# A change to a kernel

A Trainium2 kernel in raw Bass. Each change is traced through the code before it is run; then its result is given, and at the end why.

## The inputs

From the reference program:

~~~python
D_MODEL = 1024
BATCH = 1
SEQ = 256
DEPTH = 1
EPS = 1e-6
CONV_WIDTH = 4
N_BRANCHES = 3
GMLP_WIDTH = D_MODEL
GMLP_GROUPS = 8
GMLP_GROUP_DIM = GMLP_WIDTH // GMLP_GROUPS
GMLP_CHUNK = 128
LRU_WIDTH = D_MODEL
LRU_HEADS = 8
LRU_HEAD_DIM = LRU_WIDTH // LRU_HEADS
LRU_C = 8.0
SSD_WIDTH = D_MODEL
SSD_HEAD_DIM = 64
SSD_HEADS = SSD_WIDTH // SSD_HEAD_DIM
SSD_GROUPS = 4
SSD_HEADS_PER_GROUP = SSD_HEADS // SSD_GROUPS
SSD_STATE = 128
SSD_CHUNK = 128
SSD_CONV_DIM = SSD_WIDTH + 2 * SSD_GROUPS * SSD_STATE
MLP_HIDDEN = 4 * D_MODEL
GMLP_IN = 2 * GMLP_WIDTH
LRU_IN = 2 * LRU_WIDTH
SSD_IN = SSD_WIDTH + SSD_CONV_DIM + SSD_HEADS
GATE_IN = N_BRANCHES * D_MODEL
D_IN = GMLP_IN + LRU_IN + SSD_IN + GATE_IN
SPLIT_POINTS = (GMLP_IN,
                GMLP_IN + LRU_IN,
                GMLP_IN + LRU_IN + SSD_WIDTH,
                GMLP_IN + LRU_IN + SSD_WIDTH + SSD_CONV_DIM,
                GMLP_IN + LRU_IN + SSD_IN)
HEAD_DIM = 64
ATT_HEADS = 8
D_FF = 2816
def setup_inputs(seed=0):
    out = dict(first_inputs(seed))
    for name, value in second_inputs(seed + 1).items():
        if name != "x":
            out[name + "_2"] = value
    return out
def setup_inputs(seed=0):
    import zlib
    import numpy as np
    out = dict(_drawn_inputs(seed))
    spreads = {}
    factors = {'lru_b_r': 8.0,
     'lru_b_i': 6.653,
     'rwkv_w2_2': 2.798,
     'rwkv_k_k_2': 2.768,
     'rwkv_lnx_w_2': 3.679,
     'rwkv_lnx_b_2': 22.2,
     'ffn2_post_g_2': 3.543,
     'attn_out_g_2': 2.824,
     'rwkv_r_k_2': 2.892}
    for name, (base, spread) in spreads.items():
        noise = np.random.default_rng([zlib.crc32(name.encode()), seed]).standard_normal(out[name].shape)
        drawn = base * np.exp(spread * noise) if base else spread * noise
        out[name] = __import__('jax').numpy.asarray(drawn.astype(out[name].dtype))
    for name, factor in factors.items():
        out[name] = (out[name] * factor).astype(out[name].dtype)
    return out
~~~

## The kernel

This version passes the check below. Parts that the changes do not touch are left out, as marked.

~~~python
from contextlib import ExitStack
import numpy as np
import concourse.bass as bass
from concourse import mybir
F32 = mybir.dt.float32
F32R = mybir.dt.float32r
BF16 = mybir.dt.bfloat16
ALU = mybir.AluOpType
ACT = mybir.ActivationFunctionType
AX_X = mybir.AxisListType.X
P = 128
T = 256
D = 1024
KB = D // P
CH = 128
NCH = T // CH
RING = 4
WRING = 6
# ... lines 19 to 29 left out
FF2 = 22
HIDDEN = 32
LEAD = 2
RWKV_ORDER = (12, 13, 14, 4, 5, 6, 7, 0, 1, 2, 3, 8, 9, 10, 11)
# ... lines 34 to 46 left out
NCOLS = _n
class Segment:
    def __init__(self, name, dram, first, n, start, slot, operand, kt, lead):
        self.name, self.dram, self.first, self.n = name, dram, first, n
        self.start, self.slot, self.operand, self.kt, self.lead = start, slot, operand, kt, lead
class Mixed:
    def __init__(self, name, operand, hidden, order):
        self.name, self.operand, self.hidden, self.order = name, operand, hidden, order
        self.tile, self.slot = {}, {}
# ... lines 56 to 62 stand in the diff
    def __init__(self):
        self.segs, self.mixed, self.tiles, self.rings, self.before = {}, {}, [], [], []
        self.last, self.turn = {}, 0
    def tile(self, dram, index, blocks):
        self.tiles.append((dram, index, blocks * P))
    def ring(self, ring):
        self.before.append(self.last.get(ring))
        self.last[ring] = len(self.rings)
        self.rings.append(ring)
    def product(self, led=None):
        if led is None:
            self.ring(("slot", self.turn % RING))
            self.turn += 1
        else:
            self.ring(("bank", led))
    def phase(self):
        self.last, self.turn = {}, 1
    def seg(self, name, dram, first, n, operand, kt=KB, lead=0, by_token=False, order=None):
        self.segs[name] = Segment(name, dram, first, n, len(self.tiles), len(self.rings), operand, kt, lead)
        for i in range(n):
            self.tile(dram, first + (order[i] if order else i), kt)
            if not by_token:
                self.product(i if i < lead else None)
    def mix(self, name, operand, hidden, order, dram):
        m = self.mixed[name] = Mixed(name, operand, hidden, order)
        self.phase()
        for at_, (kind, j) in enumerate(order):
# ... lines 90 to 92 left out
            if kind != "down":
                self.product(at_ if at_ < LEAD else None)
def mlp_order():
    order = [("up", 0), ("up", 1)]
    for j in range(HIDDEN):
        if j + 2 < HIDDEN:
            order.append(("up", j + 2))
        order.append(("down", j))
    return order
def ffn_order():
    order = [(kind, j) for j in (0, 1) for kind in ("gate", "up")]
    for j in range(FF2):
        if j + 2 < FF2:
            order += [("gate", j + 2), ("up", j + 2)]
        order.append(("down", j))
    return order
def plan():
# ... lines 110 to 123 left out
    p.mix("mlp", "hn_mlp", "mlp_hid", mlp_order(),
          lambda kind, j: ("w_mlp_up", j) if kind == "up" else ("w_mlp_down", j))
    def ffn(name):
        p.mix(name, f"hn_{name}", f"{name}_hid", ffn_order(),
              lambda kind, j: (f"{name}_down", j) if kind == "down" else (f"{name}_gu", 2 * j + (kind == "up")))
    ffn("ffn1")
    p.phase()
    p.seg("rwkv_in", "w_in_2", 12, 15, "hn_mix", lead=LEAD, order=RWKV_ORDER)
    p.seg("qkv", "w_in_2", 0, 12, "hn_mix")
    p.seg("out_2", "w_out_2", 0, 8, "y_mix", by_token=True)
    ffn("ffn2")
    return p
OPERANDS = [("hn", 8, "A"), ("y_c", 8, "B0"), ("y_a", 8, "B1"), ("y_b", 8, "B0"), ("merged", 8, "A"),
# ... lines 137 to 143 stand in the diff
def tiles(n):
    return ((i, i % RING, i // RING) for i in range(n))
def at(eng, i, size=1):
    return bass.ds(i * size, size)
class Steps:
    def __init__(self, eng, sem):
        self.eng, self.sem, self.n = eng, sem, 0
    def do(self, ins):
        ins.then_inc(self.sem, 1)
        self.n += 1
    def settle(self, back=0):
        self.eng.wait_ge(self.sem, self.n - back)
SMALL_EVENTS = (
    "x_in x_half consts_in late_in lru_w_in step_v step_a sq rms_mm rms_sqrt hi_ready lo_ready tiles_used evacuated "
    "act_out op_ready zeroed taps ssd_silu conv_done dt_mm dt_scaled sp_z sp_act dt_made "
# ... lines 159 to 162 left out
    "hid_t hid_hi acc_done tok_ev tok_sq tok_sd turned op_hi inv_h inv_wide mean_h h_root gains_in x_gained "
# ... lines 164 to 170 left out
def allocate(nc, ctx):
# ... lines 172 to 176 left out
    k.raw = sb("raw_ring", [P, WRING, TILE])
    k.wlo = nc.alloc_sbuf_tensor_at("weight_lo", [P, WRING, TILE], F32R, offset=raw_at)
    k.whi = sb("weight_hi", [P, WRING, TILE], F32R)
# ... lines 180 to 185 left out
    k.rs = sb("rs", [P, T])
# ... lines 187 to 190 left out
    k.wdt = sb("dt_weight", [P, KB, 16])
    k.wdt_hi = sb("dt_weight_hi", [P, KB, 16], F32R)
    k.wdt_lo = sb("dt_weight_lo", [P, KB, 16], F32R)
    k.pre = sb("pre", [P, RING, T])
    k.small = sb("small", [P, 640])
    arena_floats = 22592
    arena_at = -(-nc.sbuf_base // 32) * 32
    k.arena = sb("arena", [P, arena_floats + 6 * KB * T])
    k.operand = {}
    for n, name in enumerate(("A", "B0", "B1")):
        off = arena_at + 4 * (arena_floats + 2 * n * KB * T)
# ... lines 202 to 207 stand in the diff
    k.decay_bank = k.bank[0:2] + k.slots[0:2]
    k.lane = [k.bank[0:3], [k.bank[3]] + k.slots[0:2]]
    k.chain_bank, k.y_bank = k.slots[2], k.slots[3]
    k.score_bank, k.prob_bank = k.chain_bank, k.y_bank
    k.turn_bank = [k.bank[2], k.slots[1]]
    k.landed = [ctx.enter_context(nc.semaphore(f"landed{i}")) for i in range(WRING)]
    k.s = {name: ctx.enter_context(nc.semaphore(name)) for name in SMALL_EVENTS}
    k.plan = plan()
    k.segs, k.mixed = k.plan.segs, k.plan.mixed
    k.total = len(k.plan.tiles)
    k.widths = [w for _, _, w in k.plan.tiles]
    k.product = [(k.slots if where == "slot" else k.bank)[i] for where, i in k.plan.rings]
    k.before = k.plan.before
    k.made, n = {}, 0
    for name, blocks, buf in OPERANDS:
        k.made[name] = Operand(n, blocks, k.operand[buf])
        n += blocks
    uses = {g.operand: g.start + g.n for g in k.segs.values()}
    for m in k.mixed.values():
        uses[m.operand] = max(t for (kind, _), t in m.tile.items() if kind != "down") + 1
        uses[m.hidden] = max(t for (kind, _), t in m.tile.items() if kind == "down") + 1
# ... lines 229 to 231 left out
    for name, _, buf in OPERANDS:
        k.made[name].free = last_use.get(buf, 0)
        last_use[buf] = uses[name]
    k.act_before, k.act_after, n = {}, {}, 0
    for name, blocks in ACT_SEGMENTS:
        k.act_before[name], n = n, n + blocks
        k.act_after[name] = n
    def region(start, blocks, width=T):
        return k.arena[:, start:start + blocks * width].rearrange("p (b t) -> p b t", b=blocks)
# ... lines 241 to 278 left out
    k.hid = k.v
# ... lines 280 to 314 left out
    k.xs, k.sa, k.st = units(0), units(512), units(2048)
# ... lines 316 to 361 left out
def sync_program(k, sp, a, out):
    sp.dma_start(k.x[:, 0:4, :], a["x"][:, 0:4, :]).then_inc(k.s["x_in"], 16)
    for t, (dram, index, w) in enumerate(k.plan.tiles):
        slot = t % WRING
        if t == 1:
            sp.dma_start(k.x[:, 4:8, :], a["x"][:, 4:8, :]).then_inc(k.s["x_half"], 16)
        if t >= WRING:
            sp.wait_ge(k.s["tiles_used"], t - WRING + 1)
        sp.dma_start(k.raw[:, slot, 0:w], a[dram][index, :, 0:w]).then_inc(k.landed[slot], 16)
    for i, (m, half) in enumerate(BY_TOKENS):
        cols = slice(512 * half, 512 * half + 512)
# ... lines 373 to 375 left out
def gpsimd_program(k, pool):
    def low_parts(first, last):
        for t in range(first, last):
            slot, w = t % WRING, k.widths[t]
            pool.wait_ge(k.s["hi_ready"], t + 1)
            for part in (slice(0, w // 2), slice(w // 2, w)):
                last = k.nc.gpsimd.tensor_tensor(k.wlo[:, slot, part], k.raw[:, slot, part],
                                                 k.whi[:, slot, part].bitcast(F32), ALU.subtract)
# ... lines 384 to 388 left out
    pool.wait_ge(k.s["decay_exp"], 1)
    pool.wait_ge(k.s["bonus_mm"], 1)
    b_ = k.cbaq[:, 1].rearrange("p d b t -> p (d b) t")
    k.nc.gpsimd.tensor_tensor(b_, k.ia, k.en, ALU.mult).then_inc(k.s["cb_made"], 1)
    pool.wait_ge(k.s["cbaq_made"], 2)
    low_parts(before_rwkv, k.total)
def block_product(k, ps, slot, op, b, blocks):
    n = slice(b * P, (b + 1) * P)
    mm, w_hi, w_lo = k.nc.tensor.matmul, k.whi[:, slot, n], k.wlo[:, slot, n]
# ... lines 398 to 419 stand in the diff
    op = k.made[seg.operand]
    if seg.lead:
        leading(k, pe, seg.start, seg.slot, op, seg.kt)
    for i in range(seg.lead, seg.n):
        tile_product(k, pe, seg.start + i, seg.slot + i, op, seg.kt, first=i == 0)
        if after:
            after(i)
BY_TOKENS = ((0, 0), (0, 1), (1, 0), (1, 1))
# ... lines 428 to 432 left out
def token_product(k, pe, t, op, j, n, order, ready=None):
    mm, slot, b = k.nc.tensor.matmul, t % WRING, j % KB
# ... lines 435 to 439 left out
    for m, half in order:
        tok = slice(m * P, (m + 1) * P)
        hi, lo = op.hi[:, b, tok], op.lo[:, b, tok]
        ps, cols = k.bank[2 * m + half][:], slice(512 * half, 512 * half + 512)
        mm(ps, hi, k.whi[:, slot, cols], start=j == 0, stop=False)
        mm(ps, lo, k.whi[:, slot, cols], start=False, stop=False)
        last = mm(ps, hi, k.wlo[:, slot, cols], start=False, stop=j == n - 1)
        if j == n - 1 and (m, half) != (1, 1):
            last.then_inc(k.s["acc_done"], 1)
    if order[-1] == (1, 1):
        last.then_inc(k.s["tiles_used"], 1)
def turn(k, pe, p, src, slots_used):
    pe.wait_ge(k.s["evacuated"], slots_used)
# ... lines 453 to 460 left out
def turn_stream(k, pe, p, slots_used, natural=False):
    pe.wait_ge(k.s["evacuated"], slots_used)
    for m, first, last in ((0, 0, KB), (1, 0, KB // 2), (1, KB // 2, KB)):
# ... lines 464 to 469 left out
def column_sums(k, src, blocks, bank, weights=None):
    for b in range(blocks):
        last = k.nc.tensor.matmul(bank, (weights or k.ones)[:], src[:, b, :], start=b == 0, stop=b == blocks - 1)
    return last
def tensor_program(k, pe):
    s, mm, c = k.s, k.nc.tensor.matmul, Small(k)
    pe.wait_ge(s["consts_in"], 16 * CONST_DMAS)
    norms = [0]
    def rms_sum(norm, b, src):
        pe.wait_ge(s["sq"], KB * norm + b + 1)
        last = mm(k.bank[0][:, 0:T], k.ones[:], src[:, b, :], start=b == 0, stop=b == KB - 1)
# ... lines 481 to 489 left out
        dense(k, pe, name, after=after)
# ... lines 491 to 498 left out
        last = mm(ps, k.wdt_lo[:, b, :], op.hi[:, b, :], start=False, stop=b == KB - 1)
# ... lines 500 to 532 left out
    def ssd_inputs(i):
        if i == 1:
            pe.wait_ge(s["dt_made"], 2)
            mm(k.bank[1][:, 0:32], k.tri[:], c.adt, start=True, stop=True)
            mm(k.bank[1][:, 32:64], k.ones[:], c.adt, start=True, stop=True).then_inc(s["dt_mm"], 1)
# ... lines 538 to 569 left out
    pe.wait_ge(s["evacuated"], k.segs["u"].start + 8)
# ... lines 571 to 591 left out
    pe.wait_ge(s["act_out"], k.act_after["v"])
# ... lines 593 to 606 left out
    def mix(n):
        if n >= 2:
            pe.wait_ge(s["op_ready"], k.made["y_a"].base + 2 * n - 2)
        for g in (2 * n, 2 * n + 1):
            for ch in range(NCH):
                last = mm(k.bank[n % 2][:, (g % 2) * T + ch * P:(g % 2) * T + (ch + 1) * P],
# ... lines 613 to 632 left out
    def recurrent_gates(b):
# ... lines 634 to 638 left out
        mm(k.bank[2 + b % 2][:, 0:T], k.wr[:, b, :], k.xb[:, b, :], start=True, stop=True)
        mm(k.bank[2 + b % 2][:, T:512], k.wi[:, b, :], k.xb[:, b, :], start=True, stop=True).then_inc(s["ri_mm"], 1)
# ... lines 641 to 648 left out
    def token_major(name, order):
        seg = k.segs[name]
        for b in range(seg.n - 2):
            token_product(k, pe, seg.start + b, k.made[seg.operand], b, seg.n, order)
        last_rows(seg.start + seg.n - 2, k.made[seg.operand], seg.n, order)
    scales = [0]
    def stream_scale(natural=False):
        scales[0] += 1
        pe.wait_ge(s["inv_h"], scales[0])
        for m in range(2):
            last = mm(token_half(k.bank[2][:, 0:T], m, natural), c.x_inv[:, m:m + 1].to_broadcast([P, P]), k.ident[:],
                      start=True, stop=True)
        last.then_inc(s["inv_wide"], 1)
    def mixed(name, order, scale_behind=None):
        m = k.mixed[name]
# ... lines 664 to 670 stand in the diff
                if j == 0:
                    pe.wait_ge(s["evacuated"], m.slot[first] + LEAD)
                if j < n - 2:
                    token_product(k, pe, t, hid, j, n, order)
# ... lines 675 to 681 stand in the diff
    token_major("out", BY_FEATURES)
    turn(k, pe, OUT_P, k.x_tok, slots_before("mlp"))
    mixed("mlp", BY_FEATURES)
    turn(k, pe, MLP_P, k.x_tok, slots_before("ffn1"))
    mixed("ffn1", BY_TOKENS, 4)
    turn_stream(k, pe, FFN1_P, k.segs["rwkv_in"].slot, True)
    s4 = k.slots
    def lora(which, src, banks, half=None):
        rows = slice(0, P) if half is None else slice(64 * half, 64 * half + 64)
        for b in range(AB):
            last = mm(banks[b // 2][:, (b % 2) * T:(b % 2 + 1) * T], k.lora[rows, which, b * P:(b + 1) * P],
                      src[rows, :], start=True, stop=True)
        return last
    def by_head(out, lhs, rhs, start=True, stop=True):
        for rows in (slice(0, HD), slice(HD, P)):
            last = mm(out[rows], lhs[rows], rhs[rows], start=start, stop=stop)
        return last
    def behind_rwkv(i):
        if i == LEAD:
            stream_scale(True)
        if i == 6:
            pe.wait_ge(s["rope_in"], 64)
            pe.wait_ge(s["lora_in"], 1)
            pe.wait_ge(s["evacuated"], k.segs["rwkv_in"].slot + LEAD)
            lora(0, k.us[:, 12, :], k.bank[0:2], 0)
            lora(0, k.us[:, 12, :], k.bank[2:4], 1).then_inc(s["lora_mm"], 1)
        if i == 9:
            pe.wait_ge(s["lora_sig"], 8)
            pe.wait_ge(s["evacuated"], k.segs["rwkv_in"].slot + 2)
# ... lines 711 to 714 left out
    def turn_pairs(pairs):
        for n in pairs:
            for b in (2 * n, 2 * n + 1):
                last = mm(k.bank[n][:, (b % 2) * T:(b % 2 + 1) * T], k.pre[:, 2, 0:P], k.qkv[:, b, :],
                          start=True, stop=True)
            last.then_inc(s["rope_mm"], 1)
    def behind_qkv(i):
        if i == 0:
            pe.wait_ge(s["lora_sig"], 16)
            pe.wait_ge(s["kk_norm"], 1)
            for ch in range(NCH):
                for b in range(AB):
                    last = mm(k.bank[0][:, 8 * ch + 2 * b:8 * ch + 2 * b + 2], k.kk_sq[:, b, ch * P:(ch + 1) * P],
# ... lines 728 to 740 left out
        if i == 5:
            pe.wait_ge(s["g_ev"], 1)
            pe.wait_ge(s["evacuated"], k.segs["rwkv_in"].slot + 15)
# ... lines 744 to 748 left out
        if i == 7:
            pe.wait_ge(s["v_tok_ev"], 2)
            pe.wait_ge(s["bonus_in"], 1)
            for b in range(AB):
                last = mm(k.bank[2 + b // 2][:, (b % 2) * T:(b % 2 + 1) * T], k.blk[:], k.bonus[:, b, :],
                          start=True, stop=True)
            last.then_inc(s["bonus_mm"], 1)
        if i == 8:
            pe.wait_ge(s["evacuated"], k.segs["qkv"].slot + 8)
# ... lines 758 to 763 left out
    pe.wait_ge(s["evacuated"], k.segs["qkv"].slot + 12)
# ... lines 765 to 826 left out
    def heads(bank, u, lhs, rhs, start=True, stop=True, shared=False):
# ... lines 828 to 994 left out
def vector_evacuate(k, v, name, write, first=0, last=None):
    seg = k.segs[name]
    last = seg.n if last is None else last
    for i, j, q in tiles(last - first):
        n = seg.slot + first + i
        v.wait_ge(k.s["tiles_used"], i + (seg.start + first + 1))
        write(i + first, n, j, q, k.product[n][:, 0:T])
def vector_to_scalar(k, v, name, first=0, last=None):
    base = k.act_before[name]
    def write(i, t, j, q, product):
        if base or i >= RING:
            v.wait_ge(k.s["act_out"], i + (base - RING + 1))
        k.nc.vector.tensor_tensor(k.pre[:, (base + first + j) % RING, :], product, k.rs[:],
                                  ALU.mult).then_inc(k.s["evacuated"], 1)
    vector_evacuate(k, v, name, write, first, last)
def make_operand(k, v, steps, name, first, src, scalar=None):
    op = k.made[name]
    if op.free:
        v.wait_ge(k.s["tiles_used"], op.free)
    n = len(src)
    for b in range(n + 1):
        if b < n:
            hi = op.hi[:, first + b, :]
# ... lines 1018 to 1021 left out
        if b > 0:
            steps.settle(1 if b < n else 0)
            hi, lo = op.hi[:, first + b - 1, :].bitcast(F32), op.lo[:, first + b - 1, :]
# ... lines 1025 to 1029 left out
def vector_rms(k, v, steps, sem, value, dst=None):
# ... lines 1031 to 1037 left out
        for part, b in pair:
# ... lines 1039 to 1044 left out
def gated_sum(k, v, steps, gate, first=False):
    def write(i, t, j, q, product):
        v.wait_ge(k.s["act_out"], i + (k.act_before[gate] + 1))
        g, m = k.g[:, i, :], k.m[:, i, :]
        if first:
            k.nc.vector.tensor_tensor(m, product, g, ALU.mult).then_inc(k.s["evacuated"], 1)
        else:
            steps.do(k.nc.vector.tensor_tensor(product, product, g, ALU.mult))
            steps.settle()
            k.nc.vector.tensor_tensor(m, product, m, ALU.add).then_inc(k.s["evacuated"], 1)
    return write
def merged_sum(k, v, steps, gate):
    op = k.made["merged"]
    v.wait_ge(k.s["tiles_used"], op.free)
    def write(i, t, j, q, product):
        v.wait_ge(k.s["act_out"], i + (k.act_before[gate] + 1))
# ... lines 1061 to 1065 left out
        from_, hi, lo = by_chunk(product), by_chunk(op.hi[:, i, :]), by_chunk(op.lo[:, i, :])
# ... lines 1067 to 1074 left out
        v.sem_inc(k.s["evacuated"], 1)
        v.sem_inc(k.s["op_ready"], 1)
    return write
def vector_program(k, v):
    s, c, nv = k.s, Small(k), k.nc.vector
    st = Steps(v, s["step_v"])
# ... lines 1081 to 1103 left out
    def padded(dst):
        def write(i, t, j, q, product):
            o = dst[:, at(v, i), 3:3 + T].rearrange("p o t -> p (o t)")
            k.nc.vector.tensor_tensor(o, product, k.rs[:], ALU.mult).then_inc(s["evacuated"], 1)
# ... lines 1108 to 1127 left out
    nv.tensor_tensor(k.dt_rows[0:16, :], k.bank[1][0:16, 0:T], k.rs[0:16, :], ALU.mult).then_inc(s["dt_scaled"], 1)
# ... lines 1129 to 1192 left out
    def y_out(b):
        v.wait_ge(s["y_mm"], b + 1)
        nv.scalar_tensor_tensor(k.xc[:, b, :], k.xc[:, b, :], col(k, "ssd_d", b), k.bank[2 + b % 2][:, 0:T],
                                ALU.mult, ALU.add).then_inc(s["y_ev"], 1)
# ... lines 1197 to 1245 left out
    def halves(name, first, bank):
        op = k.made[name]
        if op.free:
            v.wait_ge(s["tiles_used"], op.free)
        two = bank[:].rearrange("p (b t) -> p b t", b=2)
        hi, lo = (x[:, first:first + 2, :] for x in (op.hi, op.lo))
        st.do(nv.tensor_copy(hi, two))
        st.settle()
        nv.tensor_tensor(lo, two, hi.bitcast(F32), ALU.subtract).then_inc(s["op_ready"], 2)
    def mixed_values(n):
        v.wait_ge(s["mix_mm"], n + 1)
        two, bank = slice(2 * n, 2 * n + 2), k.bank[n % 2]
# ... lines 1258 to 1279 left out
    def lru(half, step):
        blocks = [slice(4 * half + 2 * n, 4 * half + 2 * n + 2) for n in range(2)]
        banks = k.bank[2 * half:2 * half + 2]
        wide = lambda x: x.rearrange("p b t -> p (b t)")
        st.settle()
        if step == 0:
            v.wait_ge(s["lru_at"], 3 * half + 3)
            st.do(nv.memset(k.a[:, 4 * half:4 * half + 4, 0:1], 0.0))
            for two, bank in zip(blocks, banks):
                last = nv.scalar_tensor_tensor(bank[:], wide(k.r[:, two, :]), 1.0, bank[:], ALU.add, ALU.mult)
            last.then_inc(s["lru_q"], 1)
        elif step == 1:
            v.wait_ge(s["gated_in"], KB)
            v.wait_ge(s["lru_sqrt"], half + 1)
            for two, bank in zip(blocks, banks):
                st.do(nv.tensor_tensor(bank[:], bank[:], wide(k.i[:, two, :]), ALU.mult))
        elif step == 2:
            for two, bank in zip(blocks, banks):
                st.do(nv.tensor_tensor_scan(bank[:], wide(k.a[:, two, :]), bank[:], 0.0, ALU.mult, ALU.add))
        elif step == 3:
            for two, bank in zip(blocks, banks):
                st.do(nv.tensor_tensor(bank[:], bank[:], wide(k.gt[:, two, :]), ALU.mult))
# ... lines 1302 to 1308 left out
    for i, (half, step) in enumerate(((0, 0), (1, 0), (0, 1), (0, 2), (0, 3))):
        lru(half, step)
        vector_evacuate(k, v, "branch_a", write, i + 3, i + 4)
    for i, (half, step) in enumerate(((0, 4), (0, 5), (1, 1), (1, 2), (1, 3), (1, 4), (1, 5))):
# ... lines 1313 to 1316 left out
    def token_sums(p, dst, start, order, add):
        for i, (m, half) in enumerate(order):
            if i < 3:
                v.wait_ge(s["acc_done"], 3 * p + i + 1)
            else:
                v.wait_ge(s["tiles_used"], start)
            o, ps = dst[:, m, half * 512:half * 512 + 512], k.bank[2 * m + half][:]
            nv.scalar_tensor_tensor(o, ps, add(m), o, ALU.mult, ALU.add).then_inc(s["tok_ev"], 1)
    end_of = lambda name: max(k.mixed[name].tile.values()) + 1
    high_parts = [KB]
    def lows_of(name, src, gain, b):
        op = k.made[name]
        nv.scalar_tensor_tensor(op.lo[:, b, :], src, gain, op.hi[:, b, :].bitcast(F32), ALU.mult,
                                ALU.subtract).then_inc(s["op_ready"], 1)
    def lows_of_turned(name, gain):
        v.wait_ge(s["tiles_used"], k.made[name].free)
# ... lines 1333 to 1344 left out
    st.do(nv.tensor_tensor(c.ms, c.ss[:, 0:4:2], c.ss[:, 1:4:2], ALU.add))
    st.settle()
    st.do(nv.tensor_scalar(c.ms, c.ms, 1.0 / D, EPS, ALU.mult, ALU.add))
    st.settle()
    st.do(nv.reciprocal(c.inv_sq, c.ms))
    st.settle()
    hid_done = [0]
    def low_of_hidden(m, j):
        op = k.made[m.hidden]
        v.wait_ge(s["hid_hi"], hid_done[0] + j + 1)
        if j >= KB:
# ... lines 1356 to 1371 stand in the diff
    mlp()
    token_sums(MLP_P, k.x_tok, end_of("mlp"), BY_FEATURES, lambda m: c.inv_sq[:, m:m + 1])
    st.settle()
    lows_of_turned("hn_ffn1", lambda b: c.fold[:, b:b + 1])
    v.wait_ge(s["gains_in"], 16)
    for m, half in BY_TOKENS:
        cols = slice(512 * half, 512 * half + 512)
        nv.tensor_tensor(k.f_tok[:, m, cols], k.x_tok[:, m, cols], k.gain_rows[0][:, cols],
                         ALU.mult).then_inc(s["x_gained"], 1)
    v.wait_ge(s["tok_sq"], 8)
    st.do(nv.tensor_tensor(c.h_mean, c.ss[:, 0:4:2], c.ss[:, 1:4:2], ALU.add))
    st.settle()
    st.do(nv.tensor_scalar(c.h_mean, c.h_mean, 1.0 / D, EPS, ALU.mult, ALU.add))
    v.wait_ge(s["tok_sq"], 12)
    st.do(nv.tensor_tensor(c.x_mean, c.x_ss[:, 0:4:2], c.x_ss[:, 1:4:2], ALU.add))
# ... lines 1387 to 1389 left out
    nv.scalar_tensor_tensor(c.x_mean, c.h_mean, EPS, c.x_mean, ALU.mult, ALU.add).then_inc(s["mean_h"], 1)
# ... lines 1391 to 1393 left out
    def scale_row():
        scales[0] += 1
        v.wait_ge(s["inv_wide"], scales[0])
        st.do(nv.tensor_copy(k.rs[:], k.bank[2][:, 0:T]))
        st.settle()
    def scaled_stream(j):
        if j < 4:
            m, half = BY_TOKENS[j]
            cols = slice(512 * half, 512 * half + 512)
# ... lines 1403 to 1406 left out
    def renew(row):
        for i, (m, half) in enumerate(BY_TOKENS):
            cols = slice(512 * half, 512 * half + 512)
            v.wait_ge(s["tok_sq"], sums[0] + i + 1)
            st.do(nv.tensor_tensor(k.f_tok[:, m, cols], k.bank[2 * m + half][:], row[:, cols], ALU.mult))
            if half:
# ... lines 1413 to 1415 left out
                for h in range(2):
                    cols = slice(512 * h, 512 * h + 512)
                    nv.scalar_tensor_tensor(k.x_tok[:, m, cols], k.f_tok[:, m, cols], c.inv[:, m:m + 1],
                                            k.x_tok[:, m, cols], ALU.mult, ALU.add).then_inc(s["tok_ev"], 1)
        sums[0] += 8
        roots[0] += 4
    def stream_root():
        v.wait_ge(s["tok_sd"], roots[0])
        nv.reciprocal(c.x_inv, c.sd).then_inc(s["inv_h"], 1)
    def ffn(kind, late=None):
        m, act = k.mixed[kind], k.act_before[kind]
        v.wait_ge(s["tiles_used"], k.made[m.hidden].free)
        for j in range(FF2):
            for part, kind_ in enumerate(("gate", "up")):
                n, ring = m.slot[kind_, j], (2 * j + part) % RING
# ... lines 1431 to 1437 stand in the diff
                    v.wait_ge(s["evacuated"], n + 1)
                    v.wait_ge(s["act_out"], act + j + 1)
                    nv.tensor_tensor(k.hid[:, j % KB, :], k.pre[:, ring, :], k.sg[:, j % 2, :],
                                     ALU.mult).then_inc(s["hid_t"], 1)
                    if late and 4 <= j < 4 + KB:
                        late(j - 4)
        low_of_hidden(m, FF2 - 1)
        hid_done[0] += FF2
    scale_row()
    ffn("ffn1", scaled_stream)
# ... lines 1448 to 1451 left out
    st.do(nv.tensor_tensor(sm[:, 0:15], k.cols[:, prev_g:prev_g + 15], k.cols[:, next_g:next_g + 15], ALU.add))
    st.settle()
    st.do(nv.tensor_scalar(sm[:, 0:15], sm[:, 0:15], -1.0, 1.0, ALU.mult, ALU.add))
    ka = COLS["rwkv_k_a_2"]
    st.do(nv.tensor_scalar(sm[:, 16:20], k.cols[:, ka:ka + 4], -1.0, 1.0, ALU.mult, ALU.add))
# ... lines 1457 to 1462 left out
    def plain(dst, offset=0):
        def write(i, t, j, q, product):
            o = dst[:, at(v, i), offset:offset + T].rearrange("p o t -> p (o t)")
            nv.tensor_tensor(o, product, k.rs[:], ALU.mult).then_inc(s["evacuated"], 1)
        return write
    first = k.segs["rwkv_in"].slot
    shifted = lambda n: v.wait_ge(s["evacuated"], first + n)
    def shifted_sum(i):
        b, part = RWKV_ORDER[i], k.product[first + i][:, T:2 * T]
        v.wait_ge(s["us_in"], i + 1)
        st.do(nv.scalar_tensor_tensor(part, k.upad[:, b, 0:T], col(k, "rwkv_mu_prev_2", b), part, ALU.mult, ALU.add))
        st.settle()
        nv.scalar_tensor_tensor(k.us[:, b, :], k.upad[:, b, 2:2 + T], col(k, "rwkv_mu_next_2", b), part,
                                ALU.mult, ALU.add).then_inc(s["evacuated"], 1)
    wide = lambda x: x.rearrange("p b t -> p (b t)")
    def decay_scan(d):
        x, o = wide(k.lw[:, 4 * d:4 * d + 4, :]), wide(k.lc[:, 4 * d:4 * d + 4, :])
# ... lines 1480 to 1484 left out
        st.do(nv.tensor_tensor_scan(o, k.reset, x, 0.0, ALU.mult, ALU.add))
    def decay_before():
        st.settle()
        nv.tensor_tensor(wide(k.lx), wide(k.lc), wide(k.lw), ALU.subtract).then_inc(s["l_ex"], 1)
# ... lines 1489 to 1495 left out
    def kk_applied():
        v.wait_ge(s["kk_norm"], 7)
        for n in range(2):
            last = nv.tensor_tensor(k.bank[n][:], wide(k.kk[:, 2 * n:2 * n + 2, :]), k.bank[n][:], ALU.mult)
        last.then_inc(s["kk_norm"], 1)
    def directed_keys(d):
        v.wait_ge(s["kd_in"], d + 1)
        shifted(15)
        d4 = slice(4 * d, 4 * d + 4)
# ... lines 1505 to 1553 left out
    def rope(n):
# ... lines 1555 to 1560 left out
        nv.tensor_tensor(two, two, o, ALU.add).then_inc(s["rope_ev"], 1)
    v.wait_ge(s["rope_in"], 64)
    for i, b in enumerate(RWKV_ORDER):
        seg = k.segs["rwkv_in"]
        v.wait_ge(s["tiles_used"], seg.start + i + 1)
# ... lines 1566 to 1628 left out
    def attention_root():
# ... lines 1630 to 1633 left out
        nv.tensor_reduce(sm[:, 128:144], sq.rearrange("p (g q) -> p g q", q=64), AX_X, ALU.add).then_inc(s["o_sq"], 1)
# ... lines 1635 to 1656 left out
    def first_products(j):
# ... lines 1658 to 1661 left out
        nv.tensor_tensor(nt, units(lane[1]), stack8, ALU.add).then_inc(s["nt_in"], 1)
# ... lines 1663 to 1692 left out
    def outputs(j):
# ... lines 1694 to 1698 left out
        else:
            v.wait_ge(s["y_taken"], NRC // 2)
            nv.tensor_tensor(o, y, o, ALU.add).then_inc(s["y_taken"], 1)
    def y_norm(n, stage):
# ... lines 1703 to 1715 left out
        elif stage == 2:
            nv.tensor_reduce(var, k.ysq, AX_X, ALU.add).then_inc(s["y_sq"], 1)
# ... lines 1718 to 1732 left out
    def rwkv_outputs(n, b):
# ... lines 1734 to 1743 left out
        hi, lo = (x[:, 4 + b:6 + b, n * P:(n + 1) * P].rearrange("p b (c t) -> p b c t", c=2) for x in (op.hi, op.lo))
        st.do(nv.tensor_copy(hi, y))
        st.settle()
        last = nv.tensor_tensor(lo, y, hi.bitcast(F32), ALU.subtract)
# ... lines 1748 to 1807 left out
def high_part(k, act, t):
    t += WRING - 1
    if t < k.total:
        slot, w = t % WRING, k.widths[t]
        act.wait_ge(k.landed[slot], 16 * (t // WRING + 1))
        k.nc.scalar.activation(k.whi[:, slot, 0:w], k.raw[:, slot, 0:w], ACT.Copy).then_inc(k.s["hi_ready"], 1)
def scalar_segment(k, act, name, work=None, first=0, last=None):
    seg = k.segs[name]
    last = seg.n if last is None else last
    for i, j, q in tiles(last - first):
        high_part(k, act, seg.start + first + i)
        if work is not None:
            act.wait_ge(k.s["evacuated"], i + (seg.slot + first + 1))
            work(i + first, j, q)
def scalar_function(k, act, name, func, dst, bias=None, first=0):
    base = k.act_before[name]
    def work(i, j, q):
# ... lines 1825 to 1831 left out
        ins.then_inc(k.s["act_out"], 1)
    return work
def scalar_program(k, act, a):
    s, c, na = k.s, Small(k), k.nc.scalar
    st = Steps(act, s["step_a"])
    f = na.activation
    for dst, name in ((k.cols[:], "cols"), (k.ones[:], "ones")):
        act.dma_start(dst, a[name]).then_inc(s["consts_in"], 16)
    def first_high(t):
        act.wait_ge(k.landed[t], 16)
        f(k.whi[:, t, :], k.raw[:, t, :], ACT.Copy).then_inc(s["hi_ready"], 1)
    act.wait_ge(s["consts_in"], 16 * CONST_DMAS)
    op = k.made["hn"]
    for half in range(2):
        act.wait_ge(s["x_half" if half else "x_in"], 16)
        for b in range(4 * half, 4 * half + 4):
            f(op.hi[:, b, :], k.x[:, b, :], ACT.Copy, scale=col(k, "norm_mix_g", b)).then_inc(s["op_hi"], 1)
# ... lines 1849 to 1863 left out
    for dst, name in ((k.gws, "gmlp_w"), (k.bs, "gmlp_b"), (k.blk[:], "blk"), (k.stack[:], "stack"),
                      (k.ident[:], "ident"), (k.tri[:], "tri"), (k.wdt[:], "w_dt"), (c.dtb_alog, "dt_rows")):
        act.dma_start(dst, a[name]).then_inc(s["late_in"], 16)
    root(k.bank[0])
    def first_taps(p):
        if p >= 3:
            act.wait_ge(s["conv_done"], p - 2)
        act.wait_ge(s["evacuated"], 2 * p + 2)
# ... lines 1872 to 1913 left out
    for n in range(SSD_HEADS // 2):
# ... lines 1915 to 1917 left out
        bank = k.decay_bank[n % 4]
        for i in range(2):
            for ch in range(NCH):
                h, part = ch * 16 + 2 * n + i, slice(ch * P, (ch + 1) * P)
# ... lines 1922 to 1946 left out
    def lru_taps(n):
        if n >= 2:
            act.wait_ge(s["lru_conv"], n - 1)
        act.wait_ge(s["evacuated"], k.segs["xb"].slot + 8)
# ... lines 1951 to 1999 left out
        for bank in k.bank[2 * half:2 * half + 2]:
# ... lines 2001 to 2021 left out
    def part(x, m, half):
# ... lines 2023 to 2031 left out
    def sums_norm(p, start, scale, bias):
        f(c.warm, k.eps[:, 0:1], ACT.Sqrt)
        for i, (m, half) in enumerate(BY_TOKENS):
            if i < 3:
                act.wait_ge(s["acc_done"], 3 * p + i + 1)
            else:
                act.wait_ge(s["tiles_used"], start)
            row_squares(k.bank[2 * m + half][:], c.ss[:, i:i + 1])
            row_root(m, half, scale, bias)
    def stream_norm(p):
        for i, (m, half) in enumerate(BY_TOKENS):
            act.wait_ge(s["tok_ev"], 4 * p + i + 1)
            row_squares(part(k.x_tok, m, half), c.ss[:, i:i + 1])
            row_root(m, half, 1.0, k.eps[:, 0:1])
    hid_done = [0]
    def highs_of_turned(p, name, gain, late):
        op = k.made[name]
        act.wait_ge(s["tiles_used"], op.free)
        for b in range(KB):
            if b % 2 == 0:
                act.wait_ge(s["turned"], 4 * p + b // 2 + 1)
            f(op.hi[:, b, :], k.slots[b // 2][:, (b % 2) * T:(b % 2 + 1) * T], ACT.Copy,
# ... lines 2054 to 2056 left out
    def high_of_hidden(m, j):
        op = k.made[m.hidden]
        if j >= KB:
            act.wait_ge(s["tiles_used"], m.tile["down", j - KB] + 1)
        f(op.hi[:, j % KB, :], k.hid[:, j % KB, :], ACT.Copy).then_inc(s["hid_hi"], 1)
    highs_of_turned(OUT_P, "hn_mlp", lambda b: col(k, "norm_mlp_g", b), lambda: None)
    for i, (m, half) in enumerate(BY_FEATURES):
        row_squares(part(k.x_tok, m, half), c.ss[:, 2 * m + half:2 * m + half + 1])
    scalar_segment(k, act, "out", None, KB - AFTER, KB)
    act.dma_start(k.arena[:, 16432:16432 + 2 * D], a["gain_rows"][:, 0:2 * D]).then_inc(s["gains_in"], 16)
    m = k.mixed["mlp"]
    act.wait_ge(s["tiles_used"], k.made[m.hidden].free)
    for kind, j in m.order:
        t = m.tile[kind, j]
# ... lines 2071 to 2087 stand in the diff
    last_high_part(m, 1)
    for i, (m_, half) in enumerate(BY_FEATURES):
        row_squares(part(k.x_tok, m_, half), c.ss[:, 2 * m_ + half:2 * m_ + half + 1])
    for i, (m_, half) in enumerate(BY_TOKENS):
        act.wait_ge(s["x_gained"], i + 1)
        row_squares(part(k.f_tok, m_, half), c.x_ss[:, i:i + 1])
    last_high_part(m, 2)
    act.wait_ge(s["mean_h"], 1)
    f(c.h_roots, c.h_means, ACT.Sqrt).then_inc(s["h_root"], 1)
    def ffn(kind):
        m = k.mixed[kind]
        act.wait_ge(s["tiles_used"], k.made[m.hidden].free)
        for kind_, j in m.order:
            if (kind_, j) not in m.order[-AFTER:]:
                high_part(k, act, m.tile[kind_, j])
            if kind_ == "gate":
                act.wait_ge(s["evacuated"], m.slot["gate", j] + 1)
                f(k.sg[:, j % 2, :], k.pre[:, 2 * j % RING, :], ACT.Silu).then_inc(s["act_out"], 1)
                if j:
                    act.wait_ge(s["hid_t"], hid_done[0] + j)
                    high_of_hidden(m, j - 1)
            elif kind_ == "up" and j == FF2 - 1:
                act.wait_ge(s["hid_t"], hid_done[0] + FF2)
                high_of_hidden(m, j)
        hid_done[0] += FF2
    ffn("ffn1")
    end_of = lambda name: max(k.mixed[name].tile.values()) + 1
    sums_norm(FFN1_P, end_of("ffn1"), 4.0, c.eps4)
    act.dma_start(k.lora, a["lora"]).then_inc(s["rope_in"], 16)
    act.dma_start(k.pre[:, 0, :], a["rope_cos"]).then_inc(s["rope_in"], 16)
    act.dma_start(k.pre[:, 1, :], a["rope_sin"]).then_inc(s["rope_in"], 16)
    act.dma_start(k.pre[:, 2, 0:P], a["rope_turn"]).then_inc(s["rope_in"], 16)
    act.dma_start(k.reset, a["reset"]).then_inc(s["masks_in"], 16)
    highs_of_turned(FFN1_P, "hn_mix", lambda b: col(k, "mix_pre_g_2", b), lambda: last_high_part(k.mixed["ffn1"], 0))
    last_high_part(k.mixed["ffn1"], 1)
    stream_norm(FFN1_P)
    last_high_part(k.mixed["ffn1"], 2)
    act.dma_start(k.att_mask, a["att_mask"]).then_inc(s["att_in"], 16)
    sm = k.small
    first = k.segs["rwkv_in"].slot
    shifted = lambda n: act.wait_ge(s["evacuated"], first + n)
    def shift_first(i):
        b = RWKV_ORDER[i]
        act.wait_ge(s["padded"], i + 1)
        f(k.product[first + i][:, T:2 * T], k.upad[:, b, 1:T + 1], ACT.Copy, scale=sm[:, b:b + 1]).then_inc(s["us_in"], 1)
    def sigmoids(dst, made, bias):
        act.wait_ge(s["lora_mm"], made)
        for n in range(8):
            f(dst[:, n, :], k.bank[n // 2][:, (n % 2) * T:(n % 2 + 1) * T], ACT.Sigmoid,
# ... lines 2137 to 2317 left out
        before = (s < r) if d == 0 else (s > r)
# ... lines 2319 to 2328 left out
def build_program(nc, a, out):
    with ExitStack() as ctx:
# ... lines 2331 to 2333 left out
        def _(sp):
            sync_program(k, sp, a, out)
        @block.gpsimd
        def _(pool):
            gpsimd_program(k, pool)
        @block.scalar
        def _(act):
            scalar_program(k, act, a)
        @block.vector
        def _(v):
            vector_program(k, v)
        @block.tensor
        def _(pe):
# ... lines 2347 to 2412 left out
~~~

## The check

Each version is built for the chip and then run in the instruction-level simulator with its race detector on. The run must end, and the outputs must be finite and agree with the reference within bounds. A version can fail by a data race, a semaphore race, a deadlock, NaN or inf, wrong values, a read of memory that it has not written, or a refusal by the build. The simulator fills memory that was never written with NaN and refuses most reads of bytes that still belong to an earlier tile.

## Change 1, to the kernel above

~~~diff
--- before.py
+++ after.py
@@ -56,7 +56,7 @@
 class Operand:
     def __init__(self, base, n, parts):
         self.base, self.n, self.free = base, n, 0
-        self.hi, self.lo = parts
+        self.hi, self.lo, self.both = parts
 class Kit:
     pass
 class Plan:
@@ -137,7 +137,7 @@
             ("hn_mlp", 8, "B0"), ("mlp_hid", HIDDEN, "B1"), ("hn_ffn1", 8, "B0"), ("ffn1_hid", FF2, "B1"),
             ("hn_mix", 8, "A"), ("y_mix", 8, "A"), ("hn_ffn2", 8, "B0"), ("ffn2_hid", FF2, "B1")]
 ACT_SEGMENTS = [("z", 8), ("v", 8), ("u", 8), ("gt", 8), ("gate_c", 8), ("gate_a", 8), ("gate_b", 8),
-                ("mlp", HIDDEN), ("ffn1", FF2), ("ffn2", FF2)]
+                ("ffn1", FF2), ("ffn2", FF2)]
 OUT_P, MLP_P, FFN1_P, MIX_P, FFN2_P = range(5)
 TOKENS = np.r_[RC:3 * RC, 0:RC, 3 * RC:T]
 CONST_DMAS = 2
@@ -202,6 +202,7 @@
         k.operand[name] = [
             nc.alloc_sbuf_tensor_at(f"operand_{name}_{part}", [P, KB, T], F32R, offset=off + 4 * h * KB * T)
             for h, part in enumerate(("hi", "lo"))]
+        k.operand[name].append(nc.alloc_sbuf_tensor_at(f"operand_{name}_both", [P, 2, KB, T], F32R, offset=off))
     k.slots = [ctx.enter_context(nc.psum_tensor(f"product{i}", [P, 512], F32)) for i in range(RING)]
     k.bank = [ctx.enter_context(nc.psum_tensor(f"bank{i}", [P, 512], F32)) for i in range(4)]
     k.conv_bank = [k.bank[0], k.bank[1], k.bank[3]]
@@ -398,22 +399,33 @@
     mm(ps, w_hi, op.hi[:, b, :], start=b == 0, stop=False)
     mm(ps, w_hi, op.lo[:, b, :], start=False, stop=False)
     return mm(ps, w_lo, op.hi[:, b, :], start=False, stop=b == blocks - 1)
-def leading(k, pe, t0, n0, op, kt):
+def wide_block_product(k, bank, slot, op, b, blocks):
+    n = slice(b * P, (b + 1) * P)
+    mm, w_hi, w_lo = k.nc.tensor.matmul, k.whi[:, slot, n], k.wlo[:, slot, n]
+    mm(bank[:].rearrange("p (h t) -> p h t", h=2), w_hi, op.both[:, :, b, :], start=b == 0, stop=False)
+    return mm(bank[:, 0:T], w_lo, op.hi[:, b, :], start=False, stop=b == blocks - 1)
+def leading(k, pe, t0, n0, op, kt, wide=False):
     pe.wait_ge(k.s["lo_ready"], t0 + LEAD)
     for b in range(kt):
         pe.wait_ge(k.s["op_ready"], op.base + b + 1)
         for i in range(LEAD):
-            last = block_product(k, k.product[n0 + i][:, 0:T], (t0 + i) % WRING, op, b, kt)
+            if wide:
+                last = wide_block_product(k, k.product[n0 + i], (t0 + i) % WRING, op, b, kt)
+            else:
+                last = block_product(k, k.product[n0 + i][:, 0:T], (t0 + i) % WRING, op, b, kt)
             if b == kt - 1:
                 last.then_inc(k.s["tiles_used"], 1)
-def tile_product(k, pe, t, n, op, kt, first=False):
+def tile_product(k, pe, t, n, op, kt, first=False, wide=False):
     pe.wait_ge(k.s["lo_ready"], t + 1)
     if k.before[n] is not None:
         pe.wait_ge(k.s["evacuated"], k.before[n] + 1)
     for b in range(kt):
         if first:
             pe.wait_ge(k.s["op_ready"], op.base + b + 1)
-        last = block_product(k, k.product[n][:, 0:T], t % WRING, op, b, kt)
+        if wide:
+            last = wide_block_product(k, k.product[n], t % WRING, op, b, kt)
+        else:
+            last = block_product(k, k.product[n][:, 0:T], t % WRING, op, b, kt)
     last.then_inc(k.s["tiles_used"], 1)
 def dense(k, pe, name, after=None):
     seg = k.segs[name]
@@ -664,7 +676,7 @@
         op, hid = k.made[m.operand], k.made[m.hidden]
         n = sum(kind == "down" for kind, _ in m.order)
         first = m.order[0]
-        leading(k, pe, m.tile[first], m.slot[first], op, KB)
+        leading(k, pe, m.tile[first], m.slot[first], op, KB, wide=True)
         for kind, j in m.order[LEAD:]:
             t, slot = m.tile[kind, j], m.slot[kind, j]
             if kind == "down":
@@ -675,7 +687,7 @@
                 elif j == n - 1:
                     last_rows(t - 1, hid, n, order)
             else:
-                tile_product(k, pe, t, slot, op, KB)
+                tile_product(k, pe, t, slot, op, KB, wide=True)
                 if scale_behind and slot == m.slot[first] + scale_behind - 1:
                     stream_scale()
     slots_before = lambda name: k.mixed[name].slot[k.mixed[name].order[0]]
@@ -1356,16 +1368,19 @@
             v.wait_ge(s["tiles_used"], m.tile["down", j - KB] + 1)
         nv.tensor_tensor(op.lo[:, j % KB, :], k.hid[:, j % KB, :], op.hi[:, j % KB, :].bitcast(F32),
                          ALU.subtract).then_inc(s["op_ready"], 1)
+    def halves_summed(dst, n):
+        return nv.tensor_reduce(dst, k.product[n][:].rearrange("p (h t) -> p t h", h=2), AX_X, ALU.add)
     def mlp():
-        m, act = k.mixed["mlp"], k.act_before["mlp"]
+        m = k.mixed["mlp"]
         v.wait_ge(s["tiles_used"], k.made[m.hidden].free)
         for j in range(HIDDEN):
-            n = m.slot["up", j]
-            v.wait_ge(s["act_out"], act + j + 1)
-            nv.tensor_tensor(k.hid[:, j % KB, :], k.product[n][:, 0:T], k.pre[:, j % RING, :],
-                             ALU.mult).then_inc(s["evacuated"], 1)
+            n, x = m.slot["up", j], k.pre[:, j % RING, :]
+            v.wait_ge(s["tiles_used"], m.tile["up", j] + 1)
+            halves_summed(x, n).then_inc(s["evacuated"], 1)
             if j:
                 low_of_hidden(m, j - 1)
+            v.wait_ge(s["evacuated"], n + 1)
+            nv.scalar_tensor_tensor(k.hid[:, j % KB, :], x, 0.0, x, ALU.max, ALU.mult).then_inc(s["hid_t"], 1)
         low_of_hidden(m, HIDDEN - 1)
         hid_done[0] += HIDDEN
     v.wait_ge(s["act_out"], k.act_after["gate_b"])
@@ -1431,7 +1446,9 @@
                 v.wait_ge(s["tiles_used"], m.tile[kind_, j] + 1)
                 if part == 0 and j >= 2:
                     v.wait_ge(s["act_out"], act + j - 1)
-                nv.tensor_tensor(k.pre[:, ring, :], k.product[n][:, 0:T], k.rs[:], ALU.mult).then_inc(s["evacuated"], 1)
+                st.do(halves_summed(k.pre[:, ring, :], n))
+                st.settle()
+                nv.tensor_tensor(k.pre[:, ring, :], k.pre[:, ring, :], k.rs[:], ALU.mult).then_inc(s["evacuated"], 1)
                 if part == 0 and j:
                     low_of_hidden(m, j - 1)
                 if part == 1:
@@ -2071,17 +2088,13 @@
         if (kind, j) not in m.order[-AFTER:]:
             high_part(k, act, t)
         if kind == "up":
-            n = m.slot["up", j]
-            act.wait_ge(s["tiles_used"], t + 1)
-            if j >= RING:
-                act.wait_ge(s["evacuated"], m.slot["up", j - RING] + 1)
-            f(k.pre[:, j % RING, :], k.product[n][:, 0:T], ACT.Relu).then_inc(s["act_out"], 1)
             if j:
-                act.wait_ge(s["evacuated"], m.slot["up", j - 1] + 1)
+                act.wait_ge(s["hid_t"], j)
                 high_of_hidden(m, j - 1)
             if j == HIDDEN - 1:
-                act.wait_ge(s["evacuated"], n + 1)
+                act.wait_ge(s["hid_t"], HIDDEN)
                 high_of_hidden(m, j)
+    hid_done[0] += HIDDEN
     def last_high_part(m, n):
         high_part(k, act, m.tile[m.order[n - AFTER]])
     highs_of_turned(MLP_P, "hn_ffn1", lambda b: c.fold[:, b:b + 1], lambda: last_high_part(k.mixed["mlp"], 0))
~~~

### Trace

1. Hunks in order.
   - `Operand` unpacks three parts.
   - `ACT_SEGMENTS` loses `("mlp", HIDDEN)`.
   - Each operand buffer gains `both`, `[P, 2, KB, T]` F32R at `off`.
   - `wide_block_product` is new: a 512-column matmul over hi and lo, then a 256-column one. `leading` and `tile_product` take `wide`, and `mixed` passes it for mlp and both ffns.
   - Vector `mlp` reduces the bank into `k.pre`, then forms relu times x into `k.hid`, with `evacuated` on the first and `hid_t` on the second.
   - Vector `ffn` reduces, settles, then scales by `k.rs`.
   - Scalar's mlp loop loses Relu, its `act_out` increment and its `tiles_used`/`evacuated` waits. It waits on `hid_t` and adds HIDDEN to `hid_done`.

2. Do the bytes of `both` match hi and lo? hi sits at `off` and lo at `off + 4*KB*T`, which is 8192 bytes later. `both[:, 1]` starts KB*T = 2048 floats in, the same 8192 bytes. The third buffer ends at `arena_floats + 6*KB*T`, exactly the arena's size, so no space is added. The bytes are written under `op.hi` and `op.lo`; `leading` waits `op_ready >= op.base + b + 1`, raised by the low part, which reads the high part first. For b = 0 the view touches only hi[0] and lo[0], two runs of 256 floats, while blocks 1 to 7 may still be being written at other addresses. Later tiles follow all eight waits on the same queue. This closes.

3. Is the wide matmul legal and is its sum right? Output is 2 x 256 fp32 = 2048 bytes, one bank, and the moving operand has 512 columns, the maximum. `token_product` uses 512 F32R columns as well. At b = 0, `start=True` clears and writes the whole bank: hi part in 0:256, lo part in 256:512. The `w_lo` matmul, `start=False`, finds set bits and adds to 0:256. For b = 1..7 both halves add. The halves sum to w_hi*hi + w_lo*hi + w_hi*lo, the old three terms.
   The upper half gets no `stop=True`: at b = 7 only the narrow matmul carries it. The Trainium skill's PSUM page says last_mm has no observable effect and that a synchronised read within a group is allowed. The bits decide the sums, and they are right.

4. Does any other use occupy the newly written upper halves? Leading products go to `bank[0]` and `bank[1]`. Before them those banks hold token results, read as whole 512-column rows, so writing 0:256 already needed those reads finished. `phase()` sets turn = 1, so the next products take slots 1, 2, 3, 0 with no `before` at first. The slots held turned blocks: `slots[1]` has block 2 low and block 3 high. All eight `op_ready` waits precede, and each low part follows the read of its own block. `stream_scale` uses `bank[2]`, a different bank. The first down product waits `evacuated` for both leads before touching all banks. No overlap remains on the printed lines.

5. mlp on Vector, j = 0: it waits `tiles_used >= m.tile["up",0]+1`, then reduces `[P,256,2]` along X into `[P,256]` fp32 from one PSUM input; that is a legal read and the output is in SBUF. `evacuated` becomes n+1, the wait `n + 1` passes only after the reduce lands, and `scalar_tensor_tensor` computes max(x,0)*x. The VectorE page warns that a same-engine read after write needs a semaphore; that wait supplies it. Both inputs are the same SBUF tile, so they share a quadrant. The result equals product times relu(product).
   j = 1: reduce, then `low_of_hidden(0)` waits `hid_hi >= 1`. Scalar at up 1 waits `hid_t >= 1`, raised at Vector step 0. No cycle.
   j = 10: the reduce writes `pre[2]`, last read at j = 6. Vector's step 7 waited `hid_hi >= 7`, which Scalar raises after `hid_t >= 7`, so that read is done. `hid[2]` was last read for j = 2 by both engines; step 3's wait on `hid_hi` covers Scalar, and op_ready followed by `tiles_used` of down 2 covers Vector's low part.
   j = 31: Scalar waits `hid_t >= 31`, then 32; Vector's closing low waits `hid_hi >= 32`. Both are met.

6. Could the weight stream deadlock with the moved waits? The order is up j, down j-2. `high_part` at tile t needs tile t+5 landed, hence `tiles_used >= t`. At up j that means down j-3, whose hidden block got its high part at Scalar's up j-2 and its low at Vector's step j-2. At down j-2 it means up j has been multiplied, which needs only earlier weights and an old slot reduced. Vector's wait for up j likewise depends on down j-3 before it, besides those weights and that old slot. The chain goes backward each time.

7. First writes of `k.pre` by Vector: was it still being read for gate_b? `v.wait_ge(k.s["act_out"], k.act_after["gate_b"])` stands before `mlp()`, and these readers are the activations that raise `act_out`. Removed increments: mlp supplied 32 `act_out`, and `ACT_SEGMENTS` drops exactly 32, so ffn1's base is 56 on both sides. Scalar's ffn waits `hid_t >= hid_done + j`; `hid_done` now starts at 32, matching mlp's 32 `hid_t`. Vector's own `hid_done` already counted HIDDEN for `hid_hi`. Only Vector raises `evacuated` and `hid_t` in this phase, so no second increment meets the waits.

8. ffn on Vector. At j = 0, ring 0: reduce, settle, then in-place scale raises `evacuated`; Scalar's Silu waits for that. At j = 2 the gate's `act_out >= act + 1` wait precedes the reduce into `pre[0]`, protecting Silu 0. Up's ring 1 was read by Vector at j = 0, covered by the `hid_hi` wait in `low_of_hidden`. `scale_row()` loads `k.rs` before. At j = 21 the same pattern holds with gate ring 2 and up ring 3. The bank is released after the scale, hence after the reduce.

9. Other users of `k.operand[...]`, `act_before["mlp"]` or `act_after["mlp"]` in omitted lines cannot be settled. No printed line uses these in a broken way. Scalar's removed `tiles_used` wait protected its own product read and, through `act_out`, Vector's, which now has its own `tiles_used` wait; the later `k.pre` DMA still follows `sums_norm` on the end of ffn1.

10. Forecast: no fault follows from the printed lines. The riskiest new access is the full-bank read whose upper half no matmul with a stop writes; its order closes on `tiles_used` from the later matmul and its sums on the set bits. The same-engine reread of `pre` closes on `v.wait_ge(s["evacuated"], n + 1)` and on `st.settle()`. A pass is expected.

Verdict before the run: it passes the check (chance of passing: 86 in 100).

### Result

The version read memory that it had not written, or went out of bounds.

~~~text
RuntimeError: Attempt to read data for sbuf tensor operand_B0_both_55 (id: 30) accessed memory that's potentially conflicting with
  - operand_B0_hi_53 (line 203, 
~~~

## Trying a fix

The message refuses a read through operand_B0_both_55 (id 30) because the bytes conflict with operand_B0_hi_53, allocated at line 203; the rest of the conflict list is cut. Change 1 added `both` at `offset=off` as a third allocation over hi and lo. High and low parts are written through `op.hi` and `op.lo`, but `wide_block_product` reads `op.both[:, :, b, :]`, an allocation that no printed line writes. Step 2 matched the addresses: `both[:, 1]` starts KB*T = 2048 floats, 8192 bytes, in, exactly where lo starts. Equal addresses do not give the read ownership of the bytes. Writers and readers need one tensor. Building all three parts from `both` where they are allocated supplies that for A, B0 and B1 together, and leaves every writer and both matmuls unchanged.

~~~diff
--- before.py
+++ after.py
@@ -200,8 +200,6 @@
     for n, name in enumerate(("A", "B0", "B1")):
         off = arena_at + 4 * (arena_floats + 2 * n * KB * T)
-        k.operand[name] = [
-            nc.alloc_sbuf_tensor_at(f"operand_{name}_{part}", [P, KB, T], F32R, offset=off + 4 * h * KB * T)
-            for h, part in enumerate(("hi", "lo"))]
-        k.operand[name].append(nc.alloc_sbuf_tensor_at(f"operand_{name}_both", [P, 2, KB, T], F32R, offset=off))
+        both = nc.alloc_sbuf_tensor_at(f"operand_{name}_both", [P, 2, KB, T], F32R, offset=off)
+        k.operand[name] = [both[:, 0, :, :], both[:, 1, :, :], both]
     k.slots = [ctx.enter_context(nc.psum_tensor(f"product{i}", [P, 512], F32)) for i in range(RING)]
     k.bank = [ctx.enter_context(nc.psum_tensor(f"bank{i}", [P, 512], F32)) for i in range(4)]
~~~

Each write through `op.hi` or `op.lo` now writes `both` itself, so the wide read meets bytes of its own tensor. Addresses, shapes, dtype and space stay the same. hi and lo become three-dimensional views, and the printed uses only slice, rearrange or bitcast them. The remaining risks are a left-out line that needs a tensor handle, and a later fault hidden so far, such as the full-bank reduce whose upper half got no stop. A pass is likely. Chance of passing: 77 in 100.

The patched version passed the check.

The run confirms that one `both` with hi and lo as its views removes the refusal; the patched version was not run on a chip. Addresses, instructions and waits stay the same, so the patch only quiets the ownership check and cures no data error. It adds no order and gives up no part of the change. By the printed lines, `Operand.__init__` could also derive `self.hi` and `self.lo` from `both`; that was not run.

## Why change 1 failed

The rule comes from the check's own wording: the simulator refuses most reads of bytes that still belong to an earlier tile. In the passing kernel `block_product` read `op.hi` and `op.lo` under the names that wrote them, which protected it. By the code, `op_ready >= op.base + b + 1` orders the writes before the wide read and the offsets agree.

The trace in hindsight. Step 2 went wrong. It noted that the bytes are "written under `op.hi` and `op.lo`", then closed on equal addresses and the `op_ready` wait, as if the checker followed addresses alone. The check's wording and the diff's second `alloc_sbuf_tensor_at` expression were enough to ask who writes under the new name. A search for a write through `op.both` finds none among the printed lines, only the read in `wide_block_product`.

Step 9 was false where it said of `k.operand[...]` that "No printed line uses these in a broken way": the added `append` and the read are both printed. Step 10 repeated the mistake by forecasting no fault and naming the bank's upper half as the riskiest access. What it said of the set bits was sound for the sums, but the new name deserved that place.

Step 2's 8192 bytes between the halves, step 3's 512 output columns and step 7's 32 increments of `hid_t` recount correctly. The patched version keeps the wide matmul, the reduces and the moved waits and passed, so the simulator met no fault in the accesses that steps 3 to 8 cover.

To carry over. When a change adds an `alloc_sbuf_tensor_at` over bytes that other tensors already cover, check that each read, through the new name or an old one, finds its bytes last written through that same name. Matching offsets and correct semaphore waits do not by themselves satisfy this simulator's ownership check.
